# A change to a kernel

A Trainium2 kernel in raw Bass. Each change is traced through the code before it is run; then its result is given, and at the end why.

## The inputs

From the reference program:

~~~python
D_MODEL = 1024
BATCH = 1
SEQ = 1024
DEPTH = 1
CHUNK = 64
PLE_DIM = 256
HEAD_DIM = 64
SWA_HEADS = 8
SWA_KV_HEADS = 2
SWA_GROUP = SWA_HEADS // SWA_KV_HEADS
WINDOW = 128
SWA_BLOCK = WINDOW
FOX_HEADS = 8
FOX_BLOCK = 128
D_FF = 4 * D_MODEL
N_BRANCH = 2
RMS_EPS = 1e-6
SWA_Q = SWA_HEADS * HEAD_DIM
SWA_KV = SWA_KV_HEADS * HEAD_DIM
FOX_W = FOX_HEADS * HEAD_DIM
GATE_W = N_BRANCH * D_MODEL
SPLIT_POINTS = tuple(np.cumsum([SWA_Q, SWA_KV, SWA_KV, FOX_W, FOX_W, FOX_W, FOX_HEADS]).tolist())
D_IN = SPLIT_POINTS[-1] + GATE_W
N_MIXERS = 2
N_POOL_LAYERS = (DEPTH + N_MIXERS - 1) // N_MIXERS
N_GLA_LAYERS = DEPTH // N_MIXERS
POOL_WIDTH = D_MODEL
POOL_WINDOWS = (2, 4, 8, 16)
POOL_GROUPS = len(POOL_WINDOWS)
POOL_GROUP_DIM = POOL_WIDTH // POOL_GROUPS
GLA_HEADS = 4
GLA_KEY_WIDTH = D_MODEL // 2
GLA_VALUE_WIDTH = D_MODEL
GLA_HEAD_K = GLA_KEY_WIDTH // GLA_HEADS
GLA_HEAD_V = GLA_VALUE_WIDTH // GLA_HEADS
GLA_GATE_RANK = 16
GLA_GATE_NORMALIZER = 16.0
def setup_inputs(seed=0):
    out = dict(first_inputs(seed))
    for name, value in second_inputs(seed + 1).items():
        if name != "x":
            out[name + "_2"] = value
    return out
def setup_inputs(seed=0):
    import zlib
    import numpy as np
    out = dict(_drawn_inputs(seed))
    spreads = {}
    factors = {'g_mix': 7.282,
     'swa_sinks': 8.0,
     'g_mlp': 3.03,
     'g_ple': 8.0,
     'norm_w_2': 4.33,
     'pool_group_b_2': 5.348,
     'final_norm_w_2': 2.831}
    for name, (base, spread) in spreads.items():
        noise = np.random.default_rng([zlib.crc32(name.encode()), seed]).standard_normal(out[name].shape)
        drawn = base * np.exp(spread * noise) if base else spread * noise
        out[name] = __import__('jax').numpy.asarray(drawn.astype(out[name].dtype))
    for name, factor in factors.items():
        out[name] = (out[name] * factor).astype(out[name].dtype)
    return out
~~~

## The kernel

This version passes the check below. Parts that the changes do not touch are left out, as marked.

~~~python
from contextlib import ExitStack
import numpy as np
import concourse.bass as bass
from concourse import mybir
F32 = mybir.dt.float32
F32R = mybir.dt.float32r
ALU = mybir.AluOpType
ACT = mybir.ActivationFunctionType
AX_X = mybir.AxisListType.X
P = 128
D = 1024
NT = 8
EPS = 1e-6
FAR = 1e38
class Queue:
    def __init__(self, sem):
        self.sem, self.count, self.ops, self.met = sem, 0, [], {}
    def wait(self, *marks):
        for m in marks:
            if m is None:
                continue
            if isinstance(m, list):
                self.wait(*m)
            elif self.met.get(id(m[0]), 0) < m[1]:
                self.met[id(m[0])] = m[1]
                self.ops.append((None, m[0], m[1]))
    def do(self, fn, *marks, signal=True):
        self.wait(*marks)
        if not signal:
            self.ops.append((fn, None, 0))
            return None
        self.count += 1
        self.ops.append((fn, self.sem, 1))
        return (self.sem, self.count)
    def run(self, eng):
        for fn, sem, n in self.ops:
            if fn is None:
                eng.wait_ge(sem, n)
            elif sem is None:
                fn(eng)
            else:
                fn(eng).then_inc(sem, n)
class DmaSem:
    def __init__(self, sem):
        self.sem, self.count = sem, 0
def build(nc, A, out):
    ctx = ExitStack()
    with ctx:
        def new_sem(name):
            return ctx.enter_context(nc.semaphore(name))
        SIZE = 212832
        arena = ctx.enter_context(nc.sbuf_tensor("arena", [P, SIZE // 4], F32))
        ARENA0 = (16481 + 31) // 32 * 32
        def at(name, off, shape, dt=F32):
            n = int(np.prod(shape[1:])) * 4
            assert off + n <= SIZE, (name, off, n)
            return nc.alloc_sbuf_tensor_at(name, list(shape), dt, offset=ARENA0 + off)
        K = 1024
        NRING = 6
# ... lines 60 to 65 stand in the diff
        INV = at("INV", o, [P, 4, 16])
        o += 256
        SM = at("SM", o, [P, 256])
        o += 1024
        OGB = o
        GB = at("GB", o, [P, D])
        o += 4096
        OH = o
        H = at("H", OH, [P, NT, D])
        OU = OH + 32 * K
        UH = at("UH", OU, [P, NT, D], F32R)
        UL = at("UL", OU + 32 * K, [P, NT, D], F32R)
        OX = OU + 64 * K
        ident, causal, tri, ones = (CST[:, i, :] for i in range(4))
        PS = ctx.enter_context(nc.psum_tensor("PS", [P, 8, 512], F32))
        pe, act, dve, pool, sp = (Queue(new_sem(f"done_{n}")) for n in ("pe", "act", "dve", "pool", "sp"))
        def dma(dst, src, ds, *marks):
            sp.wait(*marks)
            ds.count += 16
            sp.ops.append((lambda e: e.dma_start(dst, src), ds.sem, 16))
            return (ds.sem, ds.count)
        def dsem(name):
            return DmaSem(new_sem(name))
        small_at = [0]
        def small(n):
            a = small_at[0]
            small_at[0] += n
            assert small_at[0] <= 256
            return SM[:, a:a + n]
        x_v = A["x"].rearrange("b (t p) d -> p (b t) d", p=P)
        p_v = A["p"].rearrange("l b (t p) d -> p (l b t) d", p=P)
        out_v = out.rearrange("b (t p) d -> p (b t) d", p=P)
        def mat(name):
            v = A[name]
            while len(v.shape) > 2:
                v = v.rearrange("a b c -> (a b) c") if len(v.shape) == 3 else v.rearrange("a b c d -> (a b) c d")
# ... lines 102 to 111 left out
        h2_d = nc.dram_tensor("h2_scratch", [P, NT, D], F32, kind="Internal").ap()
# ... lines 113 to 122 left out
        class Slab:
# ... lines 124 to 126 left out
            def load_of(self, k):
                return self.idx[k // self.per]
            def at(self, k, c0, c1):
                need(self.load_of(min(k + 2, self.last)))
                s = self.load_of(k) % NRING
                a = (k % self.per) * self.width
                return RH[:, s, a + c0:a + c1], RL[:, s, a + c0:a + c1]
# ... lines 134 to 138 left out
        def slab_misc():
            idx = []
            for k0 in (0, 3, 6):
                nk = min(3, 8 - k0)
                rows = slice(k0 * P, (k0 + nk) * P)
# ... lines 144 to 150 left out
        S_ms = slab_misc()
# ... lines 152 to 168 left out
        raw_ds = [dsem(f"raw{i}") for i in range(NRING)]
        landed, split_done = {}, {}
        to_split = []
        def fetch(i, released=None):
            if i >= len(loads):
                return
            for view, src in loads[i][0]:
                landed[i] = dma(view(RAW[:, i % NRING, :]), src, raw_ds[i % NRING], released)
            to_split.append(i)
        def split(i):
            n, s = loads[i][1], i % NRING
            m = act.do(lambda e: e.activation(RH[:, s, 0:n], RAW[:, s, 0:n], ACT.Copy), landed[i])
            split_done[i] = dve.do(lambda e: e.tensor_tensor(RL[:, s, 0:n], RAW[:, s, 0:n], RH[:, s, 0:n].bitcast(F32),
                                                             ALU.subtract), m)
        def split_all_but(n):
            while len(to_split) > n:
                split(to_split.pop(0))
# ... lines 186 to 188 left out
        freed = [None] * 8
# ... lines 190 to 197 left out
        def products(groups, ks, order="kout", release=(), between=None):
            if order == "seq" and not release:
                split_all_but(0)
            last_use = {}
            steps = [(k, g) for k in ks for g in range(len(groups))] if order == "kout" else \
                [(k, g) for g in range(len(groups)) for k in ks]
            for n, (k, g) in enumerate(steps):
                last_use[k] = n
            ends = [None] * len(groups)
            of_load = {}
            for slab in release:
                for k in ks:
                    ld = slab.load_of(k)
                    of_load[ld] = max(of_load.get(ld, 0), last_use[k])
            for n, (k, g) in enumerate(steps):
                o_ap, b, operands = groups[g]
                (sh, sl), (mh, ml), marks = operands(k)
                first, last = k == ks[0], k == ks[-1]
                if first:
                    pe.wait(freed[b])
                pe.wait(marks)
                pe.do(lambda e, o_ap=o_ap, sh=sh, mh=mh, first=first: e.matmul(o_ap, sh, mh, start=first, stop=False),
                      signal=False)
                pe.do(lambda e, o_ap=o_ap, sh=sh, ml=ml: e.matmul(o_ap, sh, ml, start=False, stop=False), signal=False)
                out_of = [ld for ld, m in of_load.items() if m == n]
                mark = pe.do(lambda e, o_ap=o_ap, sl=sl, mh=mh, last=last:
                             e.matmul(o_ap, sl, mh, start=False, stop=last), signal=last or bool(out_of))
                if last:
                    ends[g] = mark
                for ld in sorted(out_of):
                    fetch(ld + NRING, mark)
                    if order == "kout":
                        split_all_but(2)
                if between and k in between and g == len(groups) - 1:
                    between[k]()
            return ends
        def bank(b, n=512):
            return PS[:, b, 0:n]
        u_ready = [None] * NT
        def by_columns(slab, j, half, b, hi=None, lo=None, ready=None, cols=(0, 512)):
            hi, lo, ready = hi or UH, lo or UL, ready or u_ready
            t0, t1 = 512 * half + cols[0], 512 * half + cols[1]
            def operands(k):
                r = ready(k, half) if callable(ready) else ready[t0 // P:t1 // P]
                return slab.at(k, 128 * j, 128 * j + 128), (hi[:, k, t0:t1], lo[:, k, t0:t1]), \
                    [split_done[slab.load_of(k)], r]
            return (PS[:, b, cols[0]:cols[1]], b, operands)
        def by_tokens(slab, t, b, c0=0, c1=512, hi=None, lo=None, ready=None, o_ap=None):
            hi, lo = hi or UH, lo or UL
            def operands(k):
                r = ready(k, t) if callable(ready) else (ready or u_ready)[t]
                return (hi[:, k, P * t:P * t + P], lo[:, k, P * t:P * t + P]), slab.at(k, c0, c1), \
                    [split_done[slab.load_of(k)], r]
            return (bank(b, c1 - c0) if o_ap is None else o_ap, b, operands)
        ssq, rms, rst, mhalf = small(NT), small(NT), small(NT), small(1)
        mhalf_done = pool.do(lambda e: e.memset(mhalf, -0.5))
        XS = [at(f"XT{i}", OX + 4096 * i, [P, D]) for i in range(NT)]
        xs_read, xs_m = [None] * NT, {}
        summed = {}
        def sum_squares(t, src, junk, *marks):
# ... lines 258 to 261 left out
            b = pool.do(lambda e: e.tensor_scalar(rms[:, t:t + 1], ssq[:, t:t + 1], 1.0 / D, EPS, ALU.mult, ALU.add), a)
# ... lines 263 to 269 left out
        def to_u(t, *marks):
            i, xs_mark = t % len(XS), xs_m[t]
            xs = XS[i]
            for q in range(2):
                b, = banks(1)
                pe.wait(freed[b], xs_mark, c_ready)
                for k in range(4):
                    m = pe.do(lambda e, k=k, q=q, b=b: e.transpose(
                        PS[:, b, P * k:P * k + P], xs[:, P * (4 * q + k):P * (4 * q + k) + P], ident),
                              signal=(k == 3))
                xs_read[i] = m
                src = PS[:, b, :].rearrange("p (k c) -> p k c", k=4)
                hi, lo = (v[:, 4 * q:4 * q + 4, P * t:P * t + P] for v in (UH, UL))
                a = act.do(lambda e, src=src, hi=hi: e.activation(hi, src, ACT.Copy), m, *marks)
                freed[b] = u_ready[t] = dve.do(lambda e, src=src, hi=hi, lo=lo: e.tensor_tensor(
                    lo, src, hi.bitcast(F32), ALU.subtract), a, *marks)
        x_ds = [dsem(f"x{t}") for t in range(NT)]
# ... lines 287 to 292 left out
        fetch(0)
        x_in.append(dma(H[:, 2, :], x_v[:, 2, :], x_ds[2]))
        for i in range(1, 4):
            fetch(i)
# ... lines 297 to 299 left out
        for i in range(4, NRING):
            fetch(i)
        bf, snk = small(8), small(8)
        pgb, psc = small(8), small(8)
        dma(INV[:, :, :], A["c_inv"], sc_ds)
        dma(bf, row("b_forget"), sc_ds)
        dma(snk, row("swa_sinks"), sc_ds)
        dma(pgb, A["pool_group_b_2"], sc_ds)
        sc_ready = dma(psc, A["pool_scale_2"], sc_ds)
# ... lines 309 to 320 left out
        VB = at("VB", OH, [P, 8, NT, P], F32R)
        KD = at("KD", OX, [P, 2, 2, D], F32R)
        VA = at("VA", OX + 16 * K, [P, NT, 2, P], F32R)
        QS = at("QS", OH, [P, 4, D], F32R)
        STG = [at(f"STG{i}", OX + 40 * K + 4096 * i, [P, 2, 512], F32R) for i in range(4)]
        GST = [at(f"GST{i}", OX + 32 * K + 2048 * i, [P, 512]) for i in range(2)]
        BIAS = at("BIAS", OX + 48 * K, [P, 8, 256])
        FT = at("FT", OX + 24 * K, [P, 6, 64])
        CT = at("CT", OX + 26 * K, [P, P])
# ... lines 330 to 334 left out
        def spill(dst, scale, done):
            def evac(j, h, b, end):
                i = n_stg[0] % 4
                n_stg[0] += 1
                hi, lo = STG[i][:, 0, :], STG[i][:, 1, :]
                m = act.do(lambda e: e.activation(hi, bank(b), ACT.Copy, scale=scale), end, stg_out[i])
                freed[b] = m = dve.do(lambda e: e.scalar_tensor_tensor(
                    out=lo, in0=bank(b), scalar=scale, in1=hi.bitcast(F32), op0=ALU.mult, op1=ALU.subtract), m)
# ... lines 343 to 346 left out
        def first_half_first(slab, between, evac):
            for hf in range(2):
                bs = banks(4)
                held[:] = bs
                ends = products([by_columns(slab, j, hf, bs[j]) for j in range(4)], range(8), "kout",
                                release=[slab] if hf else (), between=None if hf else between)
# ... lines 353 to 357 left out
        def heads(slab, evac):
            for j0 in (0, 2):
                bs = banks(4)
                gr = [(j, h) for h in range(2) for j in (j0, j0 + 1)]
                ends = products([by_columns(slab, j, h, bs[n]) for n, (j, h) in enumerate(gr)], range(8), "kout",
                                release=[slab] if j0 else ())
# ... lines 364 to 366 left out
        late = [{0: "s3 n3", 2: "s4 n4 u2", 4: "s5 n5", 5: "u3", 6: "s6 n6"}, {0: "s7 n7 u4", 2: "u5", 4: "u6", 6: "u7"}]
        qa_evac = spill(qa_d, 0.125, qa_out)
        bs = banks(4)
        held[:] = bs
        for q in range(2):
            ends = products([by_columns(S_qa, j, 0, bs[j], cols=(256 * q, 256 * q + 256)) for j in range(4)], range(8),
                            between={k: (lambda text=text: in_turn(text)) for k, text in late[q].items()})
        held.clear()
        for j in range(4):
            qa_evac(j, 0, bs[j], ends[j])
        turn[0] = (bs[0] + 4) % 8
        bs = banks(4)
        ends = products([by_columns(S_qa, j, 1, bs[j]) for j in range(4)], range(8), release=[S_qa])
        for j in range(4):
            qa_evac(j, 1, bs[j], ends[j])
        x_read = xs_m[NT - 1]
        F = small(64)
        F3 = F.rearrange("p (t h) -> p t h", t=NT)
        bs = banks(2)
        ends = products([by_columns(S_ms, 0, h, bs[h]) for h in range(2)], range(8))
        kd_done = []
        for h in range(2):
            sl = slice(512 * h, 512 * h + 512)
            b = bs[h]
            m = None
            for g in range(2):
                own = slice(64 * g, 64 * g + 64)
                for r in range(2):
                    to = slice(64 * r, 64 * r + 64)
                    m = act.do(lambda e, g=g, b=b, sl=sl, own=own, to=to: e.activation(
                        KD[to, g, 0, sl], PS[own, b, :], ACT.Copy), ends[h])
            for g in range(2):
                own = slice(64 * g, 64 * g + 64)
                for r in range(2):
                    to = slice(64 * r, 64 * r + 64)
                    d = dve.do(lambda e, g=g, b=b, sl=sl, own=own, to=to: e.tensor_tensor(
# ... lines 403 to 425 stand in the diff
            fa, fe, fw, fl, fm, LF = (FT[:, i, :] for i in range(6))
            fd = [f_done[t] for t in range(NT)]
            m1 = dve.do(lambda e: e.tensor_scalar(fm, F, 0.0, None, ALU.min), fd)
            m2 = dve.do(lambda e: e.tensor_scalar(fa, F, -1.0, None, ALU.mult), fd)
            m2 = dve.do(lambda e: e.tensor_tensor(fa, F, fa, ALU.min), m2)
            m3 = act.do(lambda e: e.activation(fe, fa, ACT.Exp), m2)
            m4 = dve.do(lambda e: e.tensor_scalar(fw, fe, 1.0, None, ALU.add), m3)
            m5 = act.do(lambda e: e.activation(fl, fw, ACT.Ln), m4)
            m6 = dve.do(lambda e: e.tensor_scalar(fa, fw, -1.0, None, ALU.add), m4, m3)
            m6 = dve.do(lambda e: e.tensor_tensor(fa, fe, fa, ALU.subtract), m6)
            m7 = dve.do(lambda e: e.reciprocal(fw, fw), m5, m6)
            m7 = dve.do(lambda e: e.tensor_tensor(fa, fa, fw, ALU.mult), m7)
            m7 = dve.do(lambda e: e.tensor_tensor(fl, fl, fa, ALU.add), m7)
            lf_done = dve.do(lambda e: e.tensor_tensor(LF, fm, fl, ALU.subtract), m7, m1)
            return LF.rearrange("p (t h) -> p t h", t=NT), lf_done
        def forget_sums(LF3, lf_done):
            b, = banks(1)
            pe.wait(freed[b], lf_done, c_ready)
            for t in range(NT):
                for j in range(t + 1):
                    m = pe.do(lambda e, t=t, j=j, b=b: e.matmul(PS[:, b, 8 * t:8 * t + 8], tri if j == t else ones,
                                                                LF3[:, j, :], start=(j == 0), stop=(j == t)),
                              signal=(t == NT - 1 and j == t))
            freed[b] = got = dve.do(lambda e, b=b: e.tensor_copy(C, PS[:, b, 0:64]), m)
            b, = banks(1)
            pe.wait(freed[b], got, c_ready)
            m = pe.do(lambda e, b=b: e.transpose(PS[0:64, b, 0:P], C, ident))
            freed[b] = m = act.do(lambda e, b=b: e.activation(CT[0:64, :], PS[0:64, b, 0:P], ACT.Copy, scale=-1.0), m)
            return got, dma(cn_d, CT[0:64, :], dsem("cn"), m)
        logs = forget_logs()
        heads(S_qb, spill(qb_d, 0.125, qb_out))
        c_done, cn_out = forget_sums(*logs)
        heads(S_kb, spill(kb_d, 1.0, kb_out))
        q_ds = [dsem("q_ab0"), dsem("q_ab1"), dsem("k_ab0"), dsem("k_ab1")]
        def stack(dst, src, j, r, ds, *marks):
            own = slice(64 * r, 64 * r + 64)
# ... lines 462 to 474 left out
        OA = [at("OA0", OX + 24 * K, [P, 2, D]), at("OA1", OX + 40 * K, [P, 2, D])]
# ... lines 476 to 479 left out
        def transposes(b, blocks, *ready):
            pe.wait(freed[b], *ready)
            for n, src in enumerate(blocks):
                m = pe.do(lambda e, n=n, src=src: e.transpose(PS[:, b, P * n:P * n + P], src, ident),
                          signal=(n == len(blocks) - 1))
            return m
        def high_part(b, dst, w, turned, *slot_free):
            return act.do(lambda e: e.activation(dst[:, 0:w], PS[:, b, 0:w], ACT.Copy), turned, *slot_free)
        def low_part(b, dst, hi, w, high):
            freed[b] = m = dve.do(lambda e: e.tensor_tensor(dst[:, 0:w], PS[:, b, 0:w], hi[:, 0:w].bitcast(F32),
                                                            ALU.subtract), high)
            return m
        class Sum:
            def __init__(self, b, even, odd, end):
                self.b, self.i, self.end = b, n_ev[0] % 2, end
                n_ev[0] += 1
                self.jobs = [j for j in ((slice(0, 64), slice(64, P), even), (slice(64, P), slice(0, 64), odd)) if j[2]]
            def act(self):
                b, i = self.b, self.i
                for own, other, (col, dst) in self.jobs:
                    self.copied = act.do(lambda e, own=own, other=other, col=col: e.activation(
                        col(TMP[i][own, :]), col(bank(b)[other, :]), ACT.Copy), self.end, tmp_read[i])
            def dve(self, *marks):
                b, i = self.b, self.i
                for own, other, (col, dst) in self.jobs:
                    d = dve.do(lambda e, own=own, col=col, dst=dst: e.tensor_tensor(
                        dst[own], col(bank(b)[own, :]), col(TMP[i][own, :]), ALU.add), self.copied, *marks)
                freed[b] = tmp_read[i] = d
# ... lines 508 to 512 left out
        class Window:
            def __init__(self, i, g, n):
                self.i, self.g, self.n = i, g, n
                self.w = 256 if n else P
                self.q = slice(4 * (i % 4), 4 * (i % 4) + 4)
# ... lines 518 to 520 left out
                self.summed, self.turned, self.high, self.low, self.valued = [], {}, {}, {}, {}
                self.t_before, self.pr_before = [windows[i - n] if i >= n else None for n in (2, 1)]
                windows.append(self)
            def scores(self, r):
                g, n, b = self.g, self.n, 4 + r
                s0 = P * self.tiles[0]
                pe.wait(freed[b], kd_done, qs_ready[g])
                for x in range(2):
                    for part in range(2):
                        self.end = pe.do(lambda e, a=2 * r + x, x=x, part=part: e.matmul(
                            PS[:, b, 256 * x:256 * x + 256], QS[:, a, P * n:P * n + P],
                            KD[:, g, part, s0:s0 + 256], start=(part == 0), stop=(part == 1)),
                                         signal=(x == 1 and part == 1))
            def bias(self, r):
                i, g, w, tv, b = self.i, self.g, self.w, self.tv, 4 + r
                t_free = self.t_before.turned[self.t_before.last] if self.t_before else None
                for x in range(2):
                    a = 2 * r + x
                    c = 4 * (i % 4) + a
                    self.top = freed[b] = scored[i] = dve.do(lambda e, a=a, x=x, c=c: e.tensor_tensor_reduce(
                        tv[:, a, :], PS[:, b, 256 * x:256 * x + w], BIAS[:, 4 * g + a, 256 - w:256],
                        1.0, -FAR, ALU.add, ALU.max, mx[:, c:c + 1]), self.end, bias_ready, t_free, x_read,
                                                             c_done)
            def maximum(self):
                sk, q = snk[:, 4 * self.g:4 * self.g + 4], self.q
                m = dve.do(lambda e: e.tensor_tensor(mx[:, q], mx[:, q], sk, ALU.max), self.top, sc_ready)
                self.shift = pool.do(lambda e: e.tensor_scalar(nm[:, q], mx[:, q], -1.0, None, ALU.mult), m)
                self.sink = pool.do(lambda e: e.tensor_tensor(es[:, q], sk, mx[:, q], ALU.subtract), m)
# ... lines 549 to 557 left out
            def inverse(self):
                q = self.q
                d = dve.do(lambda e: e.tensor_tensor(den[:, q], den[:, q], es[:, q], ALU.add), self.summed)
# ... lines 561 to 567 left out
            def split_high(self, k):
                before = self.pr_before
                slot_free = before.valued[min(k, before.last)] if before else x_read
                self.high[k] = high_part(6, PRH[:, k, :], 512, self.turned[k], slot_free)
            def split_low(self, k):
                self.low[k] = low_part(6, PRL[:, k, :], PRH[:, k, :], 512, self.high[k])
            def values(self, k):
                i, g, last, tile, b = self.i, self.g, self.last, self.tiles[k], 7
                if k == 0:
                    pe.wait(freed[b])
                pe.wait(self.low[k], va_done[tile])
                for part, pr in enumerate((PRH, PRL)):
                    m = pe.do(lambda e, pr=pr, part=part: e.matmul(
                        bank(b), VA[:, tile, g, :], pr[:, k, :], start=(k == 0 and part == 0),
                        stop=(k == last and part == 1)), signal=(part == 1))
# ... lines 583 to 587 left out
            def schedule(self, at):
# ... lines 589 to 602 left out
                if self.i == NT - 1:
# ... lines 604 to 607 left out
        for g in range(2):
            for n in range(NT):
                Window(NT * g + n, g, n).schedule(10 + 6.75 * (NT * g + n) + 1.5 * g)
        events.sort(key=lambda v: v[:2])
        steps = [0]
        def due(until):
            while events and events[0][0] <= until:
                _, _, fn, args = events.pop(0)
# ... lines 616 to 619 left out
        for s in range(4):
            for j in range(4):
                bs = [2 * (j % 2), 2 * (j % 2) + 1]
                ends = products([by_columns(S_gt[s], j, h, bs[h]) for h in range(2)], range(8), "kout",
                                release=[S_gt[s]] if j == 3 else (), between={k: step for k in range(8)})
                for h in range(2):
                    g = GST[h][:, :]
                    freed[bs[h]] = m = act.do(lambda e, g=g, b=bs[h]: e.activation(g, bank(b), ACT.Copy), ends[h], stored[h])
# ... lines 628 to 631 left out
        QK = [(at(f"Q{n}", oq, [P, D], F32R), at(f"K{n}", ok, [P, 2, D], F32R)) for n, oq, ok in (
            ("E", OX + 32 * K, OU + 56 * K), ("O", OU, OU + 4 * K), ("F", OX + 4 * K, OX + 8 * K))]
        NC = [at(f"NC{n}", on, [P, D]) for n, on in (("E", OU + 36 * K), ("O", OX + 48 * K), ("F", OX + 52 * K))]
        BAND, EYE = at("BAND", OX + 36 * K, [P, 3 * P], F32R), at("EYE", OX + 38 * K, [P, P], F32R)
        for dst, src in ((EYE[:, :], ident), (BAND[:, P:2 * P], causal)):
            act.do(lambda e, dst=dst, src=src: e.activation(dst, src, ACT.Copy), c_ready)
        for k, v in ((0, 0.0), (2, -FAR)):
            band_done = act.do(lambda e, k=k, v=v: e.activation(BAND[:, P * k:P * k + P], causal, ACT.Copy,
# ... lines 640 to 647 left out
        def fox_load_qk(h):
            i, j, r = place(h), h // 2, h % 2
            own = slice(64 * r, 64 * r + 64)
# ... lines 651 to 654 left out
            for part in range(2):
                for half in (slice(0, 64), slice(64, P)):
                    qk_ready[h] = dma(k[half, part, :].bitcast(F32), kb_d[j, part, own, :], qk_ds[i], marks)
        def fox_load_c(h):
            i = place(h)
            nc_in[h] = dma(NC[i].rearrange("p (t c) -> p t c", t=NT), cn_v[h].partition_broadcast(P),
# ... lines 661 to 669 left out
        OB = at("OB", OX, [P, 4, D])
# ... lines 671 to 673 left out
        TF[5, 0], TF[5, 1] = (at(f"TF5{i}", OX + (16 + 4 * i) * K, [P, D]) for i in range(2))
        TF[6, 0], TF[6, 1] = (at(f"TF6{i}", OX + (0, 32 * K)[i], [P, 768]) for i in range(2))
        TF[4, 0], TF[4, 1] = (at(f"TF4{i}", (OX + 52 * K, OU + 12 * K)[i], [P, 768]) for i in range(2))
        fmx, fnm, fden = (small(8) for _ in range(3))
        class Forget:
            def __init__(self, i, h, u):
# ... lines 680 to 686 left out
                self.turned, self.high, self.low = {}, {}, {}
                self.before = forgets.get((h - (2 if u >= 2 else 1), u))
                forgets[h, u] = self
                self.end, self.top, self.shift, self.summed, self.rden, self.normed = ([None, None] for _ in range(6))
            def cols(self, par):
                c = 2 * (self.i % 4)
                return slice(c + par, c + par + 1) if self.u == 3 else slice(c, c + 2)
            def scores(self, par):
# ... lines 695 to 699 left out
                pe.wait(freed[sb], freed[sb + 1], qk_ready[h])
                for ch in range(nb):
                    for part in range(2):
                        pe.do(lambda e, ch=ch, part=part: e.matmul(
                            PS[:, sb + ch, 0:w], q[:, P * t:P * t + P], kk[:, part, w * ch:w * ch + w],
                            start=(part == 0), stop=(part == 1 and ch < nb - 1)), signal=False)
                self.end[par] = qk_read[x] = pe.do(lambda e: e.matmul(
                    PS[:, sb + nb - 1, w - 256:w], EYE[:, :], BAND[:, band:band + 256], start=False, stop=True),
                                                   band_done)
            def bias(self, par):
                u, n, nb, x, sb = self.u, self.widths[par], self.nb, place(self.h), 2 * par
                c = 2 * (self.i % 4) + par
                s = PS[:, sb:sb + nb, 0:n // nb]
# ... lines 713 to 718 left out
                self.top[par] = freed[sb] = freed[sb + 1] = nc_read[x] = dve.do(lambda e: e.tensor_tensor_reduce(
                    tv, s, kv, 1.0, -FAR, ALU.add, ALU.max, fmx[:, c:c + 1]), self.end[par], nc_in[self.h], t_free, free_u)
            def maximum(self, par):
                cc, t = self.cols(par), 2 * self.u
                cq = C3[:, t + par:t + par + 1, self.h] if self.u == 3 else C3[:, t:t + 2, self.h]
                m = pool.do(lambda e: e.tensor_tensor(fmx[:, cc], fmx[:, cc], cq, ALU.add), self.top, c_done)
                m = pool.do(lambda e: e.tensor_tensor(fnm[:, cc], cq, fmx[:, cc], ALU.subtract), m)
# ... lines 726 to 743 left out
            def split_high(self, k):
                m = self.turns[k]
                self.high[k] = high_part(4 + m % 2, PFH[:, m % 4, :], 512, self.turned[k],
                                         pf_valued[m - 4] if m >= 4 else free_u)
            def split_low(self, k):
                m = self.turns[k]
                self.low[k] = low_part(4 + m % 2, PFL[:, m % 4, :], PFH[:, m % 4, :], 512, self.high[k])
            def values(self, k):
                h, u, b, slot = self.h, self.u, 6 + self.i % 2, self.turns[k] % 4
                if k == 0:
                    pe.wait(freed[b])
                last = 2 * u + 1
                for x in (2 * k, 2 * k + 1):
                    pe.wait(self.low[k], vb_done[x])
                    for part, pr in enumerate((PFH, PFL)):
                        m = pe.do(lambda e, x=x, pr=pr, part=part: e.matmul(
                            PS[:, b, 0:256], VB[:, h, x, :], pr[:, slot, 256 * (x % 2):256 * (x % 2) + 256],
                            start=(x == 0 and part == 0), stop=(x == last and part == 1)), signal=(part == 1))
# ... lines 762 to 795 left out
        OAH, OBH = (at(n, OH + 16 * K * i, [P, 4, D], F32R) for i, n in enumerate(("OAH", "OBH")))
        def zeros(slots, *marks):
            for k in slots:
                w = TF[k].shape[1] - P
                pool.wait(*marks)
                pool.do(lambda e, v=TF[k][:, w:w + P]: e.memset(v, 0.0), signal=False)
        OBL = at("OBL", OX, [P, 4, D], F32R)
        OAL = [at("OAL0", OX + 24 * K, [P, 2, D], F32R), at("OAL1", OX + 40 * K, [P, 2, D], F32R)]
        low = {1: [OBL[:, j, :] for j in range(4)], 0: [OAL[j // 2][:, j % 2, :] for j in range(4)]}
        ot_ready, vb_read = {}, {}
        def split_out(br, j, half):
            d = slice(512 * half, 512 * half + 512)
            src = OB[:, j, d] if br else OA[j // 2][:, j % 2, d]
            hi, lo = (OBH if br else OAH)[:, j, d], low[br][j][:, d]
            summed_up = (dve.sem, dve.count)
            a = act.do(lambda e: e.activation(hi, src, ACT.Copy), summed_up, vb_read[4 + j if br else j])
            q = dve if br and j == 3 else pool
            ot_ready[br, j, half] = q.do(lambda e: e.tensor_tensor(lo, src, hi.bitcast(F32), ALU.subtract), a)
# ... lines 814 to 829 left out
        for t0 in (0, 4):
            bs = banks(4)
            ends = products([by_tokens(S_vb, t0 + n, bs[n]) for n in range(4)], range(8), "kout",
                            release=[S_vb] if t0 else (), between=first_head if t0 else None)
            for n in range(4):
                t, b = t0 + n, bs[n]
                v = bank(b).rearrange("p (h c) -> p h c", h=8)
                m = act.do(lambda e, t=t, v=v: e.activation(VB[:, :, t, 0:64], v, ACT.Copy), ends[n], window_end)
                freed[b] = vb_done[t] = dve.do(lambda e, t=t, v=v: e.tensor_tensor(
                    VB[:, :, t, 64:P], v, VB[:, :, t, 0:64].bitcast(F32), ALU.subtract), m)
# ... lines 840 to 843 left out
        def of_branch(br, slab, j, hf, b):
            d = slice(512 * hf, 512 * hf + 512)
            def operands(k):
                return slab.at(k, P * j, P * j + P), ((OBH if br else OAH)[:, k, d], low[br][k][:, d]), \
                    [split_done[slab.load_of(k)], ot_ready[br, k, hf]]
# ... lines 849 to 856 left out
        first_ends = [products([of_branch(0, S_y[0][1], 0, hf, bs_first[hf])], range(4), "kout",
# ... lines 858 to 861 left out
        G = [at(f"G{i}", OX + 16 * K + 4096 * i, [P, 2, 512]) for i in range(2)]
        Y = [at(f"Y{i}", OX + 48 * K + 4096 * i, [P, 2, 512]) for i in range(2)]
# ... lines 864 to 876 left out
        def into_u(j, hf):
            y, d = Y[hf][:, 0, :], slice(512 * hf, 512 * hf + 512)
            m = act.do(lambda e: e.activation(UH[:, j, d], y, ACT.Copy), added[j, hf], pe_mark, attn_end)
            mix_ready[j, hf] = y_read[hf] = dve.do(lambda e: e.tensor_tensor(
                UL[:, j, d], y, UH[:, j, d].bitcast(F32), ALU.subtract), m, pe_mark)
# ... lines 882 to 884 left out
        for j in range(8):
# ... lines 886 to 891 left out
            for br, slab in ((1, sf), (0, sa)) if j else ((1, sf),):
                ends[2 * br:2 * br + 2] = products([of_branch(br, slab, jj, hf, bs[2 * br + hf]) for hf in range(2)], range(4),
                                 "kout", release=[slab] if jj == 3 else ())
# ... lines 895 to 897 left out
            for hf in range(2):
# ... lines 899 to 901 left out
                freed[ba] = m1 = dve.do(lambda e, q=q, ba=ba: e.tensor_tensor(Y[q][:, 0, :], bank(ba), G[q][:, 0, :], ALU.mult),
                                        ends[hf], g_in[i], y_read[q])
                freed[bb] = m2 = dve.do(lambda e, q=q, bb=bb: e.tensor_tensor(Y[q][:, 1, :], bank(bb), G[q][:, 1, :], ALU.mult),
# ... lines 905 to 907 left out
                added[j, hf] = pool.do(lambda e, q=q: e.tensor_tensor(Y[q][:, 0, :], Y[q][:, 0, :], Y[q][:, 1, :], ALU.add),
# ... lines 909 to 911 left out
        for t in range(NT):
            h_done[t] = dma(H[:, t, :], x_v[:, t, :], x_ds[t], y_end)
        gb_ready = dma(GB[:, :], row("g_mlp"), g_ds, attn_end)
        def add_to_h(t, c, b, mark, *marks):
            d = slice(512 * c, 512 * c + 512)
            freed[b] = dve.do(lambda e: e.tensor_tensor(H[:, t, d], bank(b), H[:, t, d], ALU.add), mark, *marks)
            return freed[b]
        def into_h(slabs, operands_of, then):
            for c in range(2):
                for t0 in (0, 4):
                    bs = banks(4)
                    if c == 0:
                        ends = products([operands_of(slabs[c], t0 + n, bs[n]) for n in range(4)], range(8), "kout",
                                        release=[slabs[c]] if t0 else ())
# ... lines 926 to 928 left out
                    for n in range(4):
                        t = t0 + n
                        end, = products([operands_of(slabs[c], t, bs[n])], range(8), "seq",
                                        release=[slabs[c]] if t == NT - 1 else ())
                        h_done[t] = add_to_h(t, c, bs[n], end, h_done[t])
                        then(t, end)
        u_free = {}
        XS = [at(f"XS{i}", OX + 48 * K + 4096 * i, [P, D]) for i in range(2)]
        xs_read = list(y_read)
        SQ = at("SQ", OX + 12 * K, [P, D])
# ... lines 939 to 944 left out
        def norm_mlp(t, end):
            u_free[t] = end
            norm_step(t, GB[:, :], gb_ready)
        into_h(S_mx, lambda s, t, b: by_tokens(s, t, b, ready=lambda k, t: mix_ready[k, t // 4]), norm_mlp)
# ... lines 949 to 951 left out
        HH, HL = (at(f"HID{n}", OX + 16 * K * i, [P, 4, D], F32R) for i, n in enumerate("HL"))
        R = [at(f"R{i}", OX + 32 * K + 2048 * i, [P, 512]) for i in range(2)]
        R2 = [at(f"RR{i}", OX + 36 * K + 2048 * i, [P, 512]) for i in range(2)]
        r_read, n_r = [y_end, y_end], [0]
        hid_ready, hid_free = {}, [[y_end, y_read]]
        PST = at("PST", OX + 40 * K, [P, NT, 256])
        p_in = dma(PST[:, :, :], p_v, dsem("p_in"), y_end)
        def squared_relu(j, hf, b, end):
            i = n_r[0] % 2
            n_r[0] += 1
            d = slice(512 * hf, 512 * hf + 512)
            freed[b] = m = dve.do(lambda e: e.tensor_scalar(R[i][:, :], bank(b), 0.0, None, ALU.max), end, r_read[i],
# ... lines 964 to 966 left out
            hid_ready[j, hf] = r_read[i] = dve.do(lambda e: e.tensor_tensor(
                HL[:, j, d], R2[i][:, :], HH[:, j, d].bitcast(F32), ALU.subtract), a, s, hid_free)
# ... lines 969 to 971 left out
        def norm_ple(t, end):
            u_free[t] = last_f1
            norm_step(t, GB[:, :], gbp_ready)
        PTH, PTL = (at(f"PLE{n}", OX + (32 + 8 * i) * K, [P, 2, D], F32R) for i, n in enumerate("HL"))
        pt_done = {}
        def ple_operand():
            parts = list(zip([(j, hf) for j in range(2) for hf in range(2)], banks(4)))
            for (j, hf), b in parts:
                pe.wait(freed[b], p_in)
                for n in range(4):
                    end = pe.do(lambda e, n=n, b=b, j=j, hf=hf: e.transpose(
                        PS[:, b, P * n:P * n + P], PST[:, 4 * hf + n, P * j:P * j + P], ident), signal=(n == 3))
            for (j, hf), b in parts:
                d = slice(512 * hf, 512 * hf + 512)
                a = act.do(lambda e, b=b, j=j, d=d: e.activation(PTH[:, j, d], bank(b), ACT.Copy), end, r_read)
                freed[b] = pt_done[j, hf] = dve.do(lambda e, b=b, j=j, d=d: e.tensor_tensor(
                    PTL[:, j, d], bank(b), PTH[:, j, d].bitcast(F32), ALU.subtract), a)
        for c in range(8):
# ... lines 990 to 993 left out
            else:
                for j0 in (0, 2):
                    bs = banks(4)
                    gr = [(j, hf) for j in (j0, j0 + 1) for hf in range(2)]
                    ends = products([by_columns(s1, j, hf, bs[n]) for n, (j, hf) in enumerate(gr)], range(8), "kout",
                                    release=[s1] if j0 else ())
# ... lines 1000 to 1004 left out
            for cc, s2 in ((0, s2a), (1, s2b)):
                for t0 in (0, 4):
                    bs = banks(4)
                    op = lambda t, b: by_tokens(s2, t, b, hi=HH, lo=HL, ready=lambda k, t: hid_ready[k, t // 4])
                    rel = [s2] if t0 else ()
                    if c == 7 and cc == 1:
                        for n in range(4):
                            t = t0 + n
                            end, = products([op(t, bs[n])], range(4), "seq", release=rel if t == NT - 1 else ())
                            h_done[t] = add_to_h(t, cc, bs[n], end, h_done[t])
                            norm_ple(t, end)
                    else:
                        ends = products([op(t0 + n, bs[n]) for n in range(4)], range(4), "kout", release=rel)
                        for n in range(4):
                            h_done[t0 + n] = add_to_h(t0 + n, cc, bs[n], ends[n], h_done[t0 + n])
                    end = (pe.sem, pe.count)
                    if c == 7 and cc == 0 and t0:
                        ple_operand()
            hid_free[0] = end
        ff_end = (pe.sem, pe.count)
        SG = [at(f"SG{i}", OX + 2048 * i, [P, 512]) for i in range(4)]
        GB2 = at("GB2", OX + 8 * K, [P, D])
        gb2_ready = dma(GB2[:, :], row("norm_w_2"), dsem("gain2"), ff_end)
        sg_read, n_sg = [ff_end] * 4, [0]
        h2_ds = [dsem(f"h2_{t}") for t in range(NT)]
        h2_stored, h_read, sq_done = {}, {}, [ff_end]
        def ple(t, c, gate, gate_end, proj, proj_end):
            i = n_sg[0] % 4
            n_sg[0] += 1
            s, d = SG[i][:, :], slice(512 * c, 512 * c + 512)
            freed[gate] = m = act.do(lambda e: e.activation(s, bank(gate), ACT.Sigmoid), gate_end, sg_read[i])
            freed[proj] = m = dve.do(lambda e: e.tensor_tensor(s, s, bank(proj), ALU.mult), m, proj_end)
            q = dve if c else pool
            h_done[t] = sg_read[i] = q.do(lambda e: e.tensor_tensor(H[:, t, d], H[:, t, d], s, ALU.add), m, h_done[t])
# ... lines 1039 to 1048 left out
        def proj_of(c, t, b):
            return by_tokens(S_pp[c], t, b, hi=PTH, lo=PTL, ready=lambda k, t: pt_done[k, t // 4])
        for t0 in (0, 4):
            bs, bp = banks(4), banks(4)
            rel = lambda slab: [slab] if t0 else ()
            if t0:
                ends = products([by_tokens(S_pg[0], t0 + n, bs[n]) for n in range(4)], range(8), "kout", release=[S_pg[0]])
            else:
                ends, held[:] = [], bs
                for n in range(4):
                    ends += products([by_tokens(S_pg[0], n, bs[n])], range(8), "seq")
# ... lines 1060 to 1065 left out
            pends = products([proj_of(0, t0 + n, bp[n]) for n in range(4)], range(2), "kout", release=[S_pp[0]] if t0 else ())
            for n in range(4):
                ple(t0 + n, 0, bs[n], ends[n], bp[n], pends[n])
        for t in range(NT):
            b, bp = banks(2)
            last = t == NT - 1
            end, = products([by_tokens(S_pg[1], t, b)], range(8), "seq", release=[S_pg[1]] if last else ())
            pend, = products([proj_of(1, t, bp)], range(2), "seq", release=[S_pp[1]] if last else ())
            u_free[t] = end
            ple(t, 1, b, end, bp, pend)
# ... lines 1076 to 1087 left out
        ple_end = h_done[NT - 1]
        YH = [at(f"YH{i}", (OH, OX)[i], [P, 4, D], F32R) for i in range(2)]
        YL = [at(f"YL{i}", (OH, OX)[i] + 16 * K, [P, 4, D], F32R) for i in range(2)]
        YF = [at(f"YF{i}", (OH, OX)[i] + 16 * K, [P, 4, D]) for i in range(2)]
        PLH, PLL = (at(f"PL{n}", OX + 32 * K + 8 * K * i, [P, 2, D], F32R) for i, n in enumerate("HL"))
        W0, W1 = (at(f"WN{i}", OX + 48 * K + 4160 * i, [P, 1040]) for i in range(2))
        h_free = [h2_stored[t] for t in range(NT)]
# ... lines 1095 to 1100 left out
        def pooled(g, j, bs, ends):
# ... lines 1102 to 1105 left out
            u = PS[:, bs[0]:bs[0] + 2, :].rearrange("p b c -> p (b c)")
# ... lines 1107 to 1138 left out
        for g in range(4):
            su, sg, sw = S_pi[g]
            gr = [(j, hf) for j in range(2) for hf in range(2)]
            if g == 0:
# ... lines 1143 to 1149 left out
                def part(slab, bank_of, marks, which, between=None, release=(), cols=(0, 512)):
                    got = products([by_columns(slab, j, hf, bank_of[2 * j + hf], cols=cols) for j, hf in which], range(8), "kout",
                                   release=release, between=between)
# ... lines 1153 to 1194 left out
        for c in range(2):
            for t0 in (0, 4):
# ... lines 1197 to 1209 left out
                for n in range(4):
                    t = t0 + n
                    if order == "seq":
                        end, = products([gs[n]], range(8), "seq", release=[S_po[c]] if t == NT - 1 else ())
                    else:
                        end = ends[n]
# ... lines 1216 to 1222 left out
        sp.wait(*out_done)
        block = ctx.enter_context(nc.Block())
        @block.sync
        def _(eng):
            sp.run(eng)
        @block.tensor
        def _(eng):
            pe.run(eng)
        @block.scalar
        def _(eng):
            act.run(eng)
        @block.vector
        def _(eng):
            dve.run(eng)
        @block.gpsimd
        def _(eng):
# ... lines 1239 to 1258 left out
def kernel(**inputs):
# ... lines 1260 to 1270 left out
    for key, a in arrays.items():
        args[key[3:]] = nc.dram_tensor(key, a.shape, mybir.dt.from_np(a.dtype), kind="ExternalInput").ap()
# ... lines 1273 to 1276 left out
~~~

## The check

Each version is built for the chip and then run in the instruction-level simulator with its race detector on. The run must end, and the outputs must be finite and agree with the reference within bounds. A version can fail by a data race, a semaphore race, a deadlock, NaN or inf, wrong values, a read of memory that it has not written, or a refusal by the build. The simulator fills memory that was never written with NaN and refuses most reads of bytes that still belong to an earlier tile.

## Change 1, to the kernel above

~~~diff
--- before.py
+++ after.py
@@ -60,6 +60,7 @@
         RH = at("RH", 0, [P, NRING, 1024], F32R)
         RAW = at("RAW", 24 * K, [P, NRING, 1024])
         RL = at("RL", 24 * K, [P, NRING, 1024], F32R)
+        RHL = at("RHL", 0, [P, 2, NRING, 1024], F32R)
         o = 48 * K
         CST = at("CST", o, [P, 4, 128])
         o += 2048
@@ -403,23 +404,46 @@
                         KD[to, g, 1, sl], PS[own, b, :], KD[own, g, 0, sl].bitcast(F32), ALU.subtract), m)
             freed[b] = d
             kd_done += [m, d]
+        VL = [at(f"VL{i}", OX + 27 * K + 1024 * i, [P, 136]) for i in range(2)]
+        VS = [at(f"VS{i}", OX + 29 * K + 1024 * i, [P, 136]) for i in range(2)]
+        vl_added, vs_read = [None, None], [None, None]
+        split_all_but(0)
         bs = banks(4)
         va_done, f_done = {}, {}
         for t in range(NT):
-            b, c = bs[t // 2], 136 * (t % 2)
-            end, = products([by_tokens(S_ms, t, b, 128, 264, o_ap=PS[:, b, c:c + 136])], range(8),
-                            release=[S_ms] if t == NT - 1 else ())
-            if t % 2:
-                two = PS[:, b, 0:272].rearrange("p (t c) -> p t c", t=2)
-                va = two[:, :, 0:P].rearrange("p t (g c) -> p t g c", g=2)
-                hi, lo = VA[:, t - 1:t + 1, :, 0:64], VA[:, t - 1:t + 1, :, 64:P]
-                m = act.do(lambda e, va=va, hi=hi: e.activation(hi, va, ACT.Copy), end)
-                va_done[t - 1] = va_done[t] = dve.do(lambda e, va=va, hi=hi, lo=lo: e.tensor_tensor(
-                    lo, va, hi.bitcast(F32), ALU.subtract), m)
-                for tt in (t - 1, t):
-                    c = 136 * (tt % 2)
-                    freed[b] = f_done[tt] = dve.do(lambda e, tt=tt, b=b, c=c: e.tensor_tensor(
-                        F3[:, tt, :], PS[:, b, c + P:c + P + 8], bf, ALU.add), m, end, sc_ready)
+            b, i = bs[t % 4], t % 2
+            pe.wait(freed[b], u_ready[t])
+            for k in range(8):
+                w_high, _ = S_ms.at(k, 128, 264)
+                ld = S_ms.load_of(k)
+                a = (k - 3 * (k // 3)) * 264 + 128
+                w_both = RHL[:, :, ld % NRING, a:a + 136]
+                tok = slice(P * t, P * t + P)
+                pe.wait(split_done[ld])
+                def high(k=k, b=b, w_both=w_both, tok=tok, **signal):
+                    return pe.do(lambda e: e.matmul(PS[:, b, 0:272].rearrange("p (a c) -> p a c", a=2), UH[:, k, tok],
+                                                    w_both, start=(k == 0), stop=(k == 7)), **signal)
+                def low(k=k, b=b, w_high=w_high, tok=tok, **signal):
+                    return pe.do(lambda e: e.matmul(PS[:, b, 0:136], UL[:, k, tok], w_high, start=False, stop=False),
+                                 **signal)
+                if k < 7:
+                    high(signal=False)
+                    end = low()
+                else:
+                    low(signal=False)
+                    end = high()
+                if t == NT - 1 and (k == 7 or S_ms.load_of(k + 1) != ld):
+                    fetch(ld + NRING, end)
+            vl, vs = VL[i], VS[i]
+            m = act.do(lambda e, vl=vl, b=b: e.activation(vl[:, :], PS[:, b, 136:272], ACT.Copy), end, vl_added[i])
+            freed[b] = vl_added[i] = m = dve.do(lambda e, vl=vl, vs=vs, b=b: e.tensor_tensor(
+                vs[:, :], PS[:, b, 0:136], vl[:, :], ALU.add), m, vs_read[i])
+            hi, lo = VA[:, t, :, 0:64], VA[:, t, :, 64:P]
+            va = vs[:, 0:P].rearrange("p (g c) -> p g c", g=2)
+            f_done[t] = dve.do(lambda e, t=t, vs=vs: e.tensor_tensor(F3[:, t, :], vs[:, P:P + 8], bf, ALU.add), m, sc_ready)
+            m = act.do(lambda e, va=va, hi=hi: e.activation(hi, va, ACT.Copy), m)
+            vs_read[i] = va_done[t] = dve.do(lambda e, va=va, hi=hi, lo=lo: e.tensor_tensor(
+                lo, va, hi.bitcast(F32), ALU.subtract), m)
         C = small(64)
         C3 = C.rearrange("p (t h) -> p t h", t=NT)
         def forget_logs():
~~~

### Trace

1. The hunks in order.
   - Hunk 1 adds `RHL`, an F32R name at arena offset 0 with shape [P, 2, 6, 1024], over `RH` and `RL`.
   - Hunk 2a adds `VL0/1` at OX+27K and +28K and `VS0/1` at OX+29K and +30K, plus marks `vl_added` and `vs_read`, and calls `split_all_but(0)`.
   - Hunk 2b replaces the `products` call for v and forget columns by hand-written matmuls. Each token tile gets 272 columns of bank `bs[t % 4]`. The weights of `high` are read through `RHL`, and slots are released by `fetch(ld + NRING, end)`.
   - Hunk 2c replaces the evacuation by an ACT copy to VL, a DVE add to VS, a DVE add to F3, an ACT copy to VA high and a DVE subtract to VA low.

2. Does `RHL` land on the right bytes? Its size is 2·6·1024·4 = 48K. Index 0 of dim 1 starts at 0, which is `RH`. Index 1 starts at 24K, which is `RL`. The constants begin at `o = 48 * K`, so nothing beyond is covered. The names are fixed-offset views. The writers are `split`'s ACT copy into `RH` and DVE subtract into `RL`. `split_done[ld]` is the DVE mark, and that DVE op waited on the ACT mark, so `pe.wait(split_done[ld])` orders both halves.

3. Is the column index the slab's own? `at` uses `(k % self.per) * self.width + c0`. `slab_misc` packs three k-tiles per load. The new code uses `(k - 3 * (k // 3)) * 264 + 128`. For k=0 this is 128, for k=2 it is 656, for k=5 it is 656 and for k=7 it is 392. The old columns 128 to 264 end at 264. The width assignment stands in omitted lines, but 3·264 = 792 fits 1024 and 264 matches the last column. The maximum end is 792.

4. Are the operands legal? The moving operand is [P, 2, 136] with a step of 6144 elements. That is a free-dimension step and fits 16 bits. The partition dimension is dim 0 with 128 rows. The output is [P, 2, 136] over `PS[:, b, 0:272]`, which is 272 fp32 or 1088 bytes, inside one 2 KiB bank. The stationary `UH[:, k, tok]` is 128 columns. Both operands are F32R.

5. Accumulation flags.
   - k=0: `high` with start=True clears the bank's bits and writes 0:272. Then `low` adds UL·WH into 0:136.
   - k=3: `high` adds to both halves and `low` to the first.
   - k=7: `low` runs first with stop=False, then `high` with stop=True covers all 272 columns.

   As the Trainium skill's PSUM page states, start clears a whole bank × quadrant. Could that destroy another open group? Each bank now holds only one tile at a time, where the old code had two closed in turn. Tiles t and t+4 share a bank, and t+4 does `pe.wait(freed[b], ...)`. No group is lost.

6. Is the arithmetic whole? Columns 0:136 hold UH·WH + UL·WH and columns 136:272 hold UH·WL. VS is their sum, the same three products as `products` formed. VS columns 0:128 reshape to (g, 64) and go to `VA[:, t, :, 0:64]`; columns 128:136 plus `bf` give F3. The values match the former ones up to summation order.

7. Bank reuse and conflicts. For t=0 the ACT copy reads 136:272 after `end`. The DVE add waits on that ACT mark and sets `freed[b]`. So ACT and DVE never read the bank together, and PE returns at t=4 only after the DVE add. At t=7 the last `freed` goes to `bs[3]`, and all four banks leave with DVE marks for t=4..7. Only one input of the add is in PSUM, since VL is in SBUF.

8. VL and VS reuse, i = t % 2.
   - t=0: ACT writes VL0, DVE reads it and `vl_added[0]` is set.
   - t=2: ACT waits for `vl_added[0]` before writing VL0.
   - VS0 is written by DVE at t=0. It is read by the DVE F3 add, the ACT high copy and the DVE low subtract; the first two wait on `m`, the VS writer.
   - The subtract waits on the ACT mark, which itself followed the VS add, so its VS and VA-high inputs are both complete.
   - t=2 waits for `vs_read[0]`, the last subtract, which also covers ACT's read and the earlier queued F3 read.

   The same holds at t=7 with slot 1.

9. Who owned OX+27K..31K before? `XT6` spans 24K..28K and `XT7` spans 28K..32K, and their last shown readers are the PE transposes in `to_u`. The first VL write waits for `end`, a later PE mark, and the tensor engine page says matmuls complete in program order. `late` places u6 and u7 within the S_qa products, before this code. The neighbours are `VA` ending at 24K, `FT` 24K..25.5K, `CT` 26K..26.5K and `GST` from 32K. VL0 at 27K plus 544 bytes touches none, nor does VS1 ending at 30K+544. Lines 330 to 334 are left out and may declare another buffer there; the printed lines do not show one.

10. Later owner: `OA0` covers OX+24K..32K, including all four scratch tiles. Its output arrives through `Sum.dve`, if `dst` is OA (those lines are omitted). Those DVE ops are queued after `va_done[7]`, whose instruction waited on ACT's last VS read. DVE is strict FIFO, and its write also waits on a PE result that follows `va_done` marks. ACT's last VL write was waited on by the t=7 add. No unordered writer is visible.

11. Slot release. At t=7 the loop fetches after k=2, k=5 and k=7, once per load. For k=2 and 5 `end` is `low()`'s signal, queued after the unsignalled `high`. For k=7 `end` is `high()`, queued after `low`. Does the DMA into `RAW`, which is `RL`'s memory, wait for the `RHL` read? In-order PE completion makes `end` cover both. Earlier tiles t<7 also precede it. The KD products carried no release, so there is no double fetch.

12. Can the split change deadlock? `split_all_but(0)` pushes ACT and DVE splits of loads already fetched. Each waits on `landed`, whose DMA waits on PE marks already queued earlier. The dropped `split_all_but(2)` after fetches leaves up to three loads unsplit. In `heads`, `slab.at` calls `need(...)` two k ahead, before `split_done` is looked up. The body of `need` is omitted, though `products` calls without release already rely on it. Every wait names an earlier operation, so program order is a valid schedule.

13. Python details: `high(signal=False)` passes the keyword through `**signal`. The defaults bind k, b and tok. `end = low()` uses signal=True. The evacuation lambdas bind `vl`, `vs`, `b` and `t`. `F3` is read later with `fd = [f_done[t] ...]`, all eight set; `va_done` likewise has eight keys.

14. Weighing: no fault was met. The riskiest new access is the PE read of the low weights through `RHL`, closed by `pe.wait(split_done[ld])` before it and `fetch(ld + NRING, end)` after it. Remaining doubt lies in omitted buffers near OX+27K and in how the builder treats the aliased F32R name. The forecast is that the version passes.

Verdict before the run: it passes the check (chance of passing: 85 in 100).

### Result

The version read memory that it had not written, or went out of bounds.

~~~text
RuntimeError: Attempt to read data for sbuf tensor RHL_52 (id: 10) accessed memory that's potentially conflicting with
  - RH_49 (line 57, 
~~~

## Trying a fix

The message refuses a read through `RHL_52` because the bytes conflict with `RH_49`; it is cut inside the entry for `RH_49`, which alone carries line 57. `RH` and `RHL` are separate allocations, both at offset 0. `split` fills slot `s` through `RH`, then `RL`; no instruction writes through `RHL`. The first v matmul reads `w_both` through `RHL`, so the bytes of its high half still belong to `RH` and those of its low half to `RL`. `pe.wait(split_done[ld])` gives order, but cannot move ownership. The added `RHL` line and its use in `w_both` set this off. Writer and reader must share one tensor. Deriving `RH` and `RL` from `RHL` keeps the wide matmul. `RL` shares bytes with `RAW`, and the wide read strides across other slots, so `RAW` should be an F32 view of the same half.

~~~diff
--- before.py
+++ after.py
@@ -58,8 +58,7 @@
         K = 1024
         NRING = 6
-        RH = at("RH", 0, [P, NRING, 1024], F32R)
-        RAW = at("RAW", 24 * K, [P, NRING, 1024])
-        RL = at("RL", 24 * K, [P, NRING, 1024], F32R)
         RHL = at("RHL", 0, [P, 2, NRING, 1024], F32R)
+        RH, RL = RHL[:, 0, :, :], RHL[:, 1, :, :]
+        RAW = RL.bitcast(F32)
         o = 48 * K
         CST = at("CST", o, [P, 4, 128])
~~~

All ring writes and reads now name `RHL`, so neither half of `w_both` belongs to another allocation. Offsets and the 48K total are unchanged, and existing marks still order DMA, split and matmul. The risks are slicing an already bitcast view, an F32 DMA into an F32R tensor, which the K tiles already use, and left-out uses of the ring. A buffer conflict near OX+27K could also appear once this fault is gone. A pass is likely. Chance of passing: 82 in 100.

The patched version was refused by the build.

~~~text
DOES NOT COMPILE: [INTERNAL_ERROR] [NCC_INLA001] Unhandled exception with message: === BIR verification failed ===
Reason: Instruction output is consumed by FP32r matmult I-825 but is not rounded to FP32r
Instruction: I-166
Opcode: DMACopy
Instruction Source: (DMACopy: I-166)Source Kernel "kernel:"File "kernel.py",line 85
Output index: 0
Argument AP:
Access Pattern: [[12288,128],[512,2],[1,512]]
Offset: 6144
Memory Location: {RHL_49}@SB<0,16512>(128x49152)#Internal DebugInfo: <RHL_49||[128, 2, 6, 1024]>
[cut]
~~~

### A second try, on top of the first

The first try's patch fell short: its shared storage took in `RAW` too, and the build stops before any simulated read. The message names DMACopy `I-166`, writing `RHL_49` at offset 6144, the start of the low half, as an output consumed by FP32r matmult `I-825` but not rounded. The source is the landing DMA, line 85. In `split`, the ACT copy and DVE subtract write the matmul operands after it; only the `RAW` view placed raw F32 input in the matmul's own tensor. `RAW` must be a separate F32 allocation over the low bytes. To keep its slots outside the span of a wide read, both tensors become slot-major: high and low of one slot adjoin, and `RAW` uses part 1 of each slot. `w_both` must index the slot first.

~~~diff
--- before.py
+++ after.py
@@ -58,7 +58,7 @@
         K = 1024
         NRING = 6
-        RHL = at("RHL", 0, [P, 2, NRING, 1024], F32R)
-        RH, RL = RHL[:, 0, :, :], RHL[:, 1, :, :]
-        RAW = RL.bitcast(F32)
+        RHL = at("RHL", 0, [P, NRING, 2, 1024], F32R)
+        RH, RL = RHL[:, :, 0, :], RHL[:, :, 1, :]
+        RAW = at("RAW", 0, [P, NRING, 2, 1024])[:, :, 1, :]
         o = 48 * K
         CST = at("CST", o, [P, 4, 128])
@@ -417,5 +417,5 @@
                 ld = S_ms.load_of(k)
                 a = (k - 3 * (k // 3)) * 264 + 128
-                w_both = RHL[:, :, ld % NRING, a:a + 136]
+                w_both = RHL[:, ld % NRING, :, a:a + 136]
                 tok = slice(P * t, P * t + P)
                 pe.wait(split_done[ld])
~~~

The DMA again writes `RAW`, which no matmul names, while both rounded halves belong to `RHL`. Six slots of 2048 words still total 48K. The wide read steps 1024 words and ends by word 1816 of its slot, inside the data that `split` wrote through `RHL`. Risks are left-out code that assumes contiguous ring tensors, a check that compares whole allocations, and an unseen buffer near OX+27K. The printed in-place `RAW` and `RL` use favours a pass. Chance of passing: 84 in 100.

The patched version passed the check.

The run confirms that one tensor for writer and reader, with `RAW` apart, passes; it was not run on a chip. The patch only quiets the check: the copy, the subtract and the wide matmul do the same work under the same waits, with the ring laid out slot by slot. The slot-major layout was not tested alone. "`RAW` should be an F32 view of the same half" proved false: the build refused it.

## Why change 1 failed

The rule that decides is the check's own: most reads of bytes that still belong to an earlier tile are refused, this matmul's among them. Before the change, the halves were read under the names that `split` wrote, and `RL` took over the `RAW` bytes before its read.

The first try's view added a second fault. For this ring, the build wants what FP32r matmuls consume to be rounded, and the landing DMA wrote unrounded F32 there.

On a chip. Only the checker objects to this; by the code and the pages no harm to the result on a chip follows (not run).

The trace in hindsight. Step 2 went wrong. It asked whether `RHL` lands on the right bytes and closed with "The names are fixed-offset views." It listed the writers, through `RH` and `RL`, and took equal addresses as enough. Yet `at` calls `nc.alloc_sbuf_tensor_at` each time, which makes a separate tensor.

Step 14 named this very read as the riskiest and closed it with a semaphore wait, which gives order but not ownership; the aliased name was left as a residual doubt.

Steps 8 and 10 lean in part on DVE queue order. The Trainium skill's Vector engine page warns that this does not make a same-engine read-after-write safe. The VS read-after-write is covered by the waits on `m`, so the result of step 8 stands.

To carry over. When a change adds a second fixed-offset allocation over live buffers and reads through it, look for a write under that same tensor before the first read; for most reads, matching addresses and a correct wait do not satisfy this simulator. When merging names to mend it, keep unrounded F32 landing data out of the tensor that FP32r matmuls read.
